# A change to a kernel

A Trainium2 kernel in Tile. Each change is traced through the code before it is run; then its result is given, and at the end why.

## The inputs

From the reference program:

~~~python
D_MODEL = 2048
BATCH = 1
SEQ = 256
DEPTH = 1
A_HEAD_DIM = 128
A_WIDTH = D_MODEL // 2
A_HEADS = A_WIDTH // A_HEAD_DIM
A_CHUNK = 64
B_HEAD_DIM = 128
B_WIDTH = D_MODEL // 2
B_HEADS = B_WIDTH // B_HEAD_DIM
Q_BLOCK = 128
D_FF = -(-(8 * D_MODEL) // (3 * 256)) * 256
N_IN = 4 * A_WIDTH + 3 * B_WIDTH + B_HEADS + 2 * D_MODEL
RMS_EPS = 1e-6
CHUNK = 64
N_META = 16
D_RWKV = 1024
RWKV_HEAD = 64
N_RWKV_HEADS = D_RWKV // RWKV_HEAD
D_DECAY_LORA = 64
D_AAA_LORA = 64
D_CONV = 1024
CONV_GROUP = 64
CONV_WIDTH = 3
LNX_EPS = 64e-5
RW_COLS = 4 * D_RWKV + D_DECAY_LORA + D_AAA_LORA
CV_COLS = 4 * D_CONV
IN_COLS = RW_COLS + CV_COLS
D_MIX = D_RWKV + D_CONV
_drawn_inputs = setup_inputs
def setup_inputs(seed=0):
    out = dict(first_inputs(seed))
    for name, value in second_inputs(seed + 1).items():
        if name != "x":
            out[name + "_2"] = value
    return out
def setup_inputs(seed=0):
    import zlib
    import numpy as np
    out = dict(_drawn_inputs(seed))
    spreads = {}
    factors = {'hgrn_norm_w': 4.455,
     'norm_mix_post': 2.983,
     'norm_ffn_pre': 3.057,
     'norm_ffn_post': 13.102,
     'w_lora_up_2': 5.448,
     'a0_2': 7.629,
     'k_k_2': 200.0,
     'k_a_2': 5.451,
     'lnx_g_2': 19.465,
     'lnx_b_2': 200.0,
     'b_fox_f': 5.033}
    for name, (base, spread) in spreads.items():
        noise = np.random.default_rng([zlib.crc32(name.encode()), seed]).standard_normal(out[name].shape)
        drawn = base * np.exp(spread * noise) if base else spread * noise
        out[name] = __import__('jax').numpy.asarray(drawn.astype(out[name].dtype))
    for name, factor in factors.items():
        out[name] = (out[name] * factor).astype(out[name].dtype)
    return out
~~~

## The kernel

This version passes the check below. Parts that the changes do not touch are left out, as marked.

~~~python
import math
from contextlib import ExitStack
import concourse.bass as bass
import concourse.tile as tile
from concourse import mybir
from concourse._compat import with_exitstack
from concourse.masks import make_identity
F32 = mybir.dt.float32
F32R = mybir.dt.float32r
U8 = mybir.dt.uint8
AF = mybir.ActivationFunctionType
ALU = mybir.AluOpType
AX = mybir.AxisListType
P = 128
D = 2048
S = 256
NM = 16
L = S + NM
KT = D // P
DFF = 5632
NH = 8
RMS_EPS = 1e-6
LNX_EPS = 64e-5
NEG = -1.0e30
WCH = 1024
EMH = math.exp(-0.5)
RATE2 = 1.2
def bc(ap, n):
    return ap.unsqueeze(len(ap.shape)).to_broadcast(list(ap.shape) + [n])
def bc_mid(ap, n):
    s = list(ap.shape)
    return ap.unsqueeze(1).to_broadcast([s[0], n] + s[1:])
# ... lines 33 to 41 left out
):
    nc = tc.nc
    pe, act, dve, pool = nc.tensor, nc.scalar, nc.vector, nc.gpsimd
    PSUM = bass.MemoryType.PSUM
    const = ctx.enter_context(tc.tile_pool(name="const", bufs=1))
    wpool = ctx.enter_context(tc.tile_pool(name="wpool", bufs=4))
    apool = ctx.enter_context(tc.tile_pool(name="apool", bufs=1))
    ps_acc = ctx.enter_context(tc.tile_pool(name="ps_acc", bufs=6, space=PSUM))
    ps_mix = ctx.enter_context(tc.tile_pool(name="ps_mix", bufs=2, space=PSUM))
    dram = ctx.enter_context(tc.tile_pool(name="dram", bufs=1, space=bass.MemoryType.DRAM))
    def acc_bank():
        b = ps_acc.tile([P, 512], F32, name="acc")
        return b
    def mix_bank():
        b = ps_mix.tile([P, 512], F32, name="mx")
        return b
    queue = []
    credit = [0.0]
    def step():
        while queue:
            try:
                return next(queue[0]) or 1.0
            except StopIteration:
                queue.pop(0)
        return 0.0
    def pump(n):
        credit[0] = min(credit[0] + n, n)
        with ExitStack() as es:
            if behind[0] is not None:
                for ins in splits[-1 - behind[0]]:
                    es.enter_context(tc.issue_after(ins.ins))
            while queue and credit[0] > 0.0:
                credit[0] -= step()
    def drain():
        while queue:
            step()
# ... lines 78 to 80 left out
    def split(hi, lo, src):
        return (
            act.copy(hi, src),
            dve.tensor_tensor(lo, src, hi.bitcast(F32), ALU.subtract),
        )
    AHEAD = 3
# ... lines 87 to 93 left out
    def plan_super(w2, c0, ncol, kts, ch=2):
        for k in range(0, len(kts), ch):
            plan.append((w2, kts[k], min(ch, len(kts) - k), c0, ncol))
    def plan_cols(w2, c0, ncol, kts, width=512, ch=2):
        for c in range(c0, c0 + ncol, width):
            plan_super(w2, c, min(width, c0 + ncol - c), kts, ch)
    def load_chunk():
        w2, k0, nk, c0, ncol = plan[pos[0]]
        pos[0] += 1
        st = wpool.tile([P, WCH], F32, name="st", bufs=3)
        n = nk * ncol
        nc.sync.dma_start(
            st[:, :n].rearrange("p (k n) -> p k n", n=ncol),
            w2[k0 * P:(k0 + nk) * P, c0:c0 + ncol].rearrange("(k p) n -> p k n", p=P),
        )
        loaded.append((st[:, :n], ncol))
    def issue_chunk():
# ... lines 111 to 116 left out
        else:
            wh, wl = (wpool.tile([P, WCH], F32R, name=name)[:, :st.shape[1]] for name in ("wh", "wl"))
# ... lines 119 to 123 left out
    def next_chunk(k0, c0, ncol):
        _, pk, nk, pc, pn = plan[pos[1]]
        assert (pk, pc, pn) == (k0, c0, ncol), (plan[pos[1]], k0, c0, ncol)
        pos[1] += 1
        while len(splits) < min(len(plan), pos[1] + AHEAD):
            issue_chunk()
        return nk, ready.pop(0)
# ... lines 131 to 157 left out
    def total(dst, ps):
        act.copy(dst, ps[:, 1, :])
        return dve.tensor_tensor(dst, ps[:, 0, :], dst, ALU.add)
    def scaled(dst, ps, row):
        total(dst, ps)
        dve.tensor_tensor(dst, dst, row, ALU.mult)
# ... lines 164 to 199 left out
    FC = 344
    OUT1_KT = list(range(8, 12)) + list(range(4)) + list(range(12, KT))
    OUT2_KT = list(range(4, 8))
    ALL_KT = list(range(KT))
# ... lines 204 to 224 left out
    ident = const.tile([P, P], F32)
    make_identity(nc, ident)
    ones = const.tile([P, P], F32)
    dve.memset(ones, 1.0)
    eps_t = const.tile([P, 2], F32)
# ... lines 230 to 232 left out
    kpool = ctx.enter_context(tc.tile_pool(name="kpool", bufs=1, side="right"))
    mixers = ExitStack()
    cb1 = mixers.enter_context(tc.tile_pool(name="cb1", bufs=1, side="right"))
    tpool = mixers.enter_context(tc.tile_pool(name="tpool", bufs=1, side="right"))
    def T(i, dt=F32):
        t = tpool.tile([P, 2048], dt, name=f"t{i}")
        return t
    def T8(i, dt=F32):
        return T(i, dt).rearrange("p (k t) -> p k t", t=S)
    def T4(i):
        return T(i, F32R).rearrange("p (k a t) -> p k a t", a=2, t=S)
    scr_stack = ExitStack()
    scr = scr_stack.enter_context(tc.tile_pool(name="scr", bufs=2, side="right"))
    x2d = x[0]
    prow = scr.tile([P, 2, P], F32, name="prow", tag="qe1", bufs=1)
    pcol = const.tile([P, 2, P], F32)
# ... lines 249 to 251 left out
    def add_rows(key, ap, g):
        n = ap.shape[0]
        nc.gpsimd.dma_start(prow[fill[g]:fill[g] + n, g, :], ap)
        rows[key] = (g, fill[g])
        fill[g] += n
    def r128(ap):
        return ap.rearrange("(n p) -> n p", p=P)
    def pv(key, i, n=1):
        g, o = rows[key]
        return pcol[:, g, o + i:o + i + n]
    def param_cols(g):
        b = mix_bank()
        pe.transpose(b[:, :P], prow[:, g, :], ident)
        dve.tensor_copy(pcol[:, g, :], b[:, :P])
    xt = [T(i) for i in (6, 7)]
    def load_x(c0, n):
        for tb in range(2):
            cs = slice(c0, c0 + n)
            nc.sync.dma_start(xt[tb][:, cs], x2d[tb * P:(tb + 1) * P, cs])
    pre_row = scr.tile([16, P], F32, name="pre_row", tag="qe0", bufs=1)
# ... lines 272 to 283 left out
    pre_col = cb1.tile([P, 16], F32)
# ... lines 285 to 287 left out
    def operand(n=S):
        t = apool.tile([P, KT, 2, n], F32R, name="opnd")
        return t
    def split_pair(t, src):
        return split(t[:, :, 0, :], t[:, :, 1, :], src)
    ah = operand()
    def x_pair(kp):
        b = mix_bank()
        for j in range(2):
            for tb in range(2):
                k = 2 * kp + j
                pe.transpose(
                    b[:, j * S + tb * P:j * S + (tb + 1) * P], xt[tb][:, k * P:(k + 1) * P], ident
                )
        bv = b.rearrange("p (k t) -> p k t", t=S)
        h = scr.tile([P, 2, S], F32, name="hq", tag="lg")
        dve.tensor_tensor(h, bv, bc(pre_col[:, 2 * kp:2 * kp + 2], S), ALU.mult)
        hold[:] = split_pair(ah[:, 2 * kp:2 * kp + 2], h)
# ... lines 306 to 310 left out
    def h_ops0(k):
        while x_pairs[0] < min(KT // 2, k // 2 + 3):
            x_pair(x_pairs[0])
            x_pairs[0] += 1
        return h_ops(k)
    def h_ops(k):
        return ah[:, k]
    def h_tok(k, tb):
        return ah[:, k]
    ssq = cb1.tile([P, 2], F32)
    rst = cb1.tile([P, 2], F32)
    rr1 = cb1.tile([P, S], F32, name="rr1")
    dg = cb1.tile([P, S], F32)
    dg_last = [None]
    def inv_norm(dst, src):
        q = act.activation(dst, src, AF.Sqrt, scale=1.0 / D, bias=eps_r)
        dve.reciprocal(dst, dst)
        return q
    def spread(r2):
        dg_last[0] = dve.tensor_tensor(
            dg.rearrange("p (b t) -> p b t", t=P), bc_mid(ident, 2), bc(r2, P), ALU.mult
        )
        b = mix_bank()
        pe.matmul(b[:, :S], ones, dg, start=True, stop=True)
        return b[:, :S]
    def token_sums(b, parts):
        for tb in range(2):
            for i, t in enumerate(parts):
                pe.matmul(
                    b[:, tb:tb + 1], t[:, tb * P:(tb + 1) * P], ones[:, 0:1],
                    start=i == 0, stop=i == len(parts) - 1,
                )
    def row_scales():
        xsq = T(2)
        for tb in range(2):
            act.activation(xsq, xt[tb], AF.Square, accum_out=ssq[:, tb:tb + 1])
            yield
        inv_norm(rst, ssq)
        for _ in range(2):
            yield
        act.copy(rr1, spread(rst))
# ... lines 352 to 355 left out
    bfox = cb1.tile([P, NH], F32)
# ... lines 357 to 365 left out
    cmask = cb1.tile([P, P], F32)
# ... lines 367 to 371 left out
    up_f = const.tile([P, P], F32)
# ... lines 373 to 377 left out
    LEVELS = [16, 8, 4, 2, 1]
    lmask = cb1.tile([P, len(LEVELS), P], U8)
    def block_upper(lev):
        nb = P // lev
        bd = scr.tile([P, P], F32, name="bd", tag="z")
# ... lines 383 to 394 left out
    def level_masks():
        prev = block_upper(32)
        for li, lev in enumerate(LEVELS):
            bd = block_upper(lev)
            mt = scr.tile([P, P], F32, name="mt", tag="pt")
# ... lines 400 to 409 left out
    e127 = cb1.tile([P, P], F32)
    pool.memset(e127, 0.0)
    pool.memset(e127[:, P - 1:P], 1.0)
    lbt = cb1.tile([P, 5, NH], F32)
    omu = const.tile([P, 33], F32)
    oka = const.tile([P, 8], F32)
# ... lines 416 to 431 left out
    def feat_section(c0, evac):
        for s in range(2):
            feat_super(c0 + 512 * s, 512, KT, h_ops0, S, lambda i, ps, s=s: evac(4 * s + i, ps))
# ... lines 435 to 439 left out
    fz = cb1.tile([P, 5, 2, NH], F32)
    def ev_bv(s, tb, ps):
        n = min(FC, 1024 - FC * s)
        act.activation(bv[:, tb, FC * s:FC * s + n], ps[:, :n], AF.Copy, scale=rst[:, tb:tb + 1])
        if n < FC:
            act.activation(fz[:, 0, tb, :], ps[:, n:], AF.Copy, scale=rst[:, tb:tb + 1])
# ... lines 446 to 452 left out
    def pipeline(stages, n):
        for t in range(n + len(stages) - 1):
            for i in reversed(range(len(stages))):
                if 0 <= t - i < n:
                    stages[i](t - i)
                    yield
    exp_last = [None]
    def fox():
# ... lines 461 to 468 left out
        for tb in range(2):
            pe.transpose(b[:NH, tb * P:(tb + 1) * P], fz[:, 4, tb, :], ident)
        fc = scr.tile([NH, 2, S], F32, name="fc", tag="qe0", bufs=1)
        dve.memset(fc[:, 0, :], 1.0)
        dve.tensor_tensor_scan(fc[:, 1, :], fc[:, 0, :], b[:NH, :S], 0.0, ALU.mult, ALU.add)
        fc_dram = dram.tile([NH, S], F32, name="fc_dram")
# ... lines 475 to 479 left out
        def scores(hd):
            b = banks[hd] = mix_bank()
            pe.matmul(b[:, 0:P], bq[:, hd, 0:P], bk[:, hd, 0:P], start=True, stop=True)
            pe.matmul(b[:, P:3 * P], bq[:, hd, P:S], bk[:, hd, :], start=True, stop=True)
        def maxima(hd):
            b = banks.pop(hd)
            lg = lgs[hd] = scr.tile([P, 3 * P], F32, name="lg", tag="lg")
# ... lines 487 to 490 left out
            st8 = sts[hd] = scr.tile([P, 8], F32, name="st8")
# ... lines 492 to 498 left out
        def normalise(hd):
            lg, st8 = lgs[hd], sts.pop(hd)
            dve.reciprocal(st8[:, 6:8], st8[:, 4:6])
            dve.tensor_scalar(lg[:, 0:P], lg[:, 0:P], st8[:, 6:7], None, ALU.mult)
            dve.tensor_scalar(lg[:, P:], lg[:, P:], st8[:, 7:8], None, ALU.mult)
        def turn(hd):
            lg = lgs.pop(hd)
            b = mix_bank()
            for j in range(3):
                pe.transpose(b[:, j * P:(j + 1) * P], lg[:, j * P:(j + 1) * P], ident)
            pt = pts[hd] = scr.tile([P, 3 * P], F32, name="pt", tag="pt")
            act.copy(pt, b[:, :3 * P])
        def values(hd):
            pt = pts.pop(hd)
            b = mix_bank()
            pe.matmul(b[:, :S], bv[:, 0, hd * P:(hd + 1) * P], pt[:, 0:S], start=True, stop=False)
            pe.matmul(b[:, P:S], bv[:, 1, hd * P:(hd + 1) * P], pt[:, S:], start=False, stop=True)
            act.copy(ob[:, hd, :], b[:, :S])
# ... lines 517 to 520 left out
    def ev_af(j, ps):
        sgn = scr.tile([P, S], F32, name="sgn", tag="pt")
        z = scr.tile([P, S], F32, name="z")
        scaled(z, ps, rr1)
        act.activation(ka[:, j, :], z, AF.Sigmoid, scale=-1.0)
        act.activation(sgn, z, AF.Sigmoid)
        pool.tensor_scalar(ka[:, j, :], ka[:, j, :], lbt[:, 4, j:j + 1], None, ALU.mult)
        pool.tensor_scalar(ba[:, j, :], sgn, lbt[:, 4, j:j + 1], lbt[:, 3, j:j + 1], ALU.mult, ALU.add)
    feat_section(1024, ev_af)
    def log_decay():
        for j in range(0, NH, 2):
            with tc.issue_after(exp_last[0].ins):
                act.activation(ba[:, j:j + 2, :], ba[:, j:j + 2, :], AF.Ln)
            yield
            for i in range(4):
                sl = ba[:, j + i // 2, (i % 2) * P:(i % 2 + 1) * P]
                dve.tensor_tensor_scan(sl, ones, sl, 0.0, ALU.mult, ALU.add)
# ... lines 538 to 543 left out
    def hgrn():
        qes = [scr.tile([P, 4, S], F32, name=f"qe{i}", bufs=1) for i in range(2)]
        kes = [scr.tile([P, 4, S], F32, name=f"ke{i}", bufs=1) for i in range(2)]
        sc8 = T(8)
        scs = sc8[:, :1024].rearrange("p (b h n) -> p b h n", b=2, h=4)
        scx = sc8[:, 1024:1536].rearrange("p (h n) -> p h n", h=4)
        for t in qes + kes + [scs]:
            pool.memset(t, 0.0)
        par = 0
        for g in range(2):
            hs = slice(4 * g, 4 * g + 4)
            bsc = None
            for lev in [128, 64, 32] + LEVELS:
                qe, ke = qes[par], kes[par]
                par ^= 1
                def v(t):
                    return t.rearrange("p h (n m) -> p (h n) m", m=2 * lev)
                bb, qq, kk = v(ba[:, hs, :]), v(aq[:, hs, :]), v(ka[:, hs, :])
                q2, k2 = v(qe), v(ke)
                nb = 4 * S // (2 * lev)
                anc = bb[:, :, lev - 1:lev]
                lo = slice(0, lev)
                hi = slice(lev, 2 * lev) if lev == 128 else slice(lev - 1, 2 * lev)
                if lev == 128:
                    act.activation(q2[:, :, hi], bb[:, :, hi], AF.Exp)
                else:
                    pool.tensor_tensor(
                        q2[:, :, hi], bb[:, :, hi], anc.to_broadcast([P, nb, lev + 1]), ALU.subtract
                    )
                    act.activation(q2[:, :, hi], q2[:, :, hi], AF.Exp)
                pool.tensor_tensor(k2[:, :, lo], anc.to_broadcast([P, nb, lev]), bb[:, :, lo], ALU.subtract)
                act.activation(k2[:, :, lo], k2[:, :, lo], AF.Exp)
                dve.tensor_tensor(q2[:, :, hi], q2[:, :, hi], qq[:, :, hi], ALU.mult)
                dve.tensor_tensor(k2[:, :, lo], k2[:, :, lo], kk[:, :, lo], ALU.mult)
                yield
                if lev == 128:
                    b = mix_bank()
                    for h in range(4):
                        pe.matmul(b[:, h * P:(h + 1) * P], ke[:, h, 0:P], qe[:, h, P:S], start=True, stop=True)
                    act.copy(scx, b.rearrange("p (h n) -> p h n", n=P))
                    yield
                    continue
                if lev >= 32:
                    for tb in range(2):
                        b = mix_bank()
                        b4 = b.rearrange("p (h n) -> p h n", n=P)
                        for n0 in range(0, P, 2 * lev):
                            r = slice(n0, n0 + lev)
                            c = slice(n0 + lev - 1, n0 + 2 * lev)
                            for h in range(4):
                                pe.matmul(
                                    b4[r, h, c], ke[:, h, tb * P + n0:tb * P + n0 + lev],
                                    qe[:, h, tb * P + c.start:tb * P + c.stop], start=True, stop=True,
                                )
                            act.copy(scs[r, tb, :, c], b4[r, :, c])
                    yield
                    continue
                li = LEVELS.index(lev)
                for tb in range(2):
                    ts = slice(tb * P, (tb + 1) * P)
                    b = mix_bank()
                    for h in range(4):
                        pe.matmul(b[:, h * P:(h + 1) * P], ke[:, h, ts], qe[:, h, ts], start=True, stop=True)
                    dve.copy_predicated(
                        scs[:, tb], bc_mid(lmask[:, li, :], 4), b.rearrange("p (h n) -> p h n", n=P)
                    )
                yield
            dk = scr.tile([P, 2, 4], F32, name="dk")
            dve.tensor_tensor(
                dk.rearrange("p b h -> p h b"), aq[:, hs, P - 1::P], ka[:, hs, P - 1::P], ALU.mult
            )
            b = mix_bank()
            pe.matmul(b[:, :8], e127, dk.rearrange("p b h -> p (b h)"), start=True, stop=True)
            dve.tensor_tensor(
                scs[:, :, :, P - 1], scs[:, :, :, P - 1], b[:, :8].rearrange("p (b h) -> p b h", h=4), ALU.add
            )
            yield
            for tb in range(2):
                b = mix_bank()
                for h in range(4):
                    o_ = b[:, h * P:(h + 1) * P]
                    hd = 4 * g + h
                    dsl = slice(hd * P, (hd + 1) * P)
                    if tb == 1:
                        pe.matmul(o_, scx[:, h, :], va[:, 0, dsl], start=True, stop=False)
                    pe.matmul(o_, scs[:, tb, h, :], va[:, tb, dsl], start=tb == 0, stop=True)
                st8 = scr.tile([P, 12], F32, name="hst")
                on = scr.tile([P, 4, P], F32, name="on", tag="lg")
                for h in range(4):
                    act.activation(on[:, h, :], b[:, h * P:(h + 1) * P], AF.Square, accum_out=st8[:, h:h + 1])
                hgrn_last[0] = act.activation(st8[:, 4:8], st8[:, 0:4], AF.Sqrt, scale=1.0 / P, bias=eps_r)
                dve.reciprocal(st8[:, 8:12], st8[:, 4:8])
                dve.tensor_tensor(on, b.rearrange("p (h n) -> p h n", n=P), bc(st8[:, 8:12], P), ALU.mult)
                yield
                b2 = mix_bank()
                for h in range(4):
                    pe.transpose(b2[:, h * P:(h + 1) * P], on[:, h, :], ident)
                ts = slice(tb * P, (tb + 1) * P)
                dve.scalar_tensor_tensor(
                    oa[:, hs, ts], b2.rearrange("p (h n) -> p h n", n=P), pv("hnw", 0),
                    ga_s[:, hs, ts], ALU.mult, ALU.mult,
                )
                yield
    queue.append(hgrn())
    for s in range(2):
        tok_super(
            2048 + 512 * s, ALL_KT, h_tok,
            lambda tb, ps, h, s=s: act.activation(
                va[:, tb, 512 * s:512 * s + 512], ps, AF.Copy, scale=rst[:, tb:tb + 1]
            ),
        )
    def ev_ag(j, ps):
        z = scr.tile([P, S], F32, name="z")
        scaled(z, ps, rr1)
        act.activation(ga_s[:, j, :], z, AF.Sigmoid)
        pool.tensor_tensor(ga_s[:, j, :], ga_s[:, j, :], z, ALU.mult)
    feat_section(3072, ev_ag)
    def cols(s, n=512):
        return slice(n * s, n * s + n)
    gb_t = [T(0), T(1)]
    for s in range(4):
        tok_super(
            9224 + 512 * s, ALL_KT, h_tok,
            lambda tb, ps, h, s=s: act.activation(gb_t[tb][:, cols(s)], ps, AF.Copy, scale=rst[:, tb:tb + 1]),
        )
    up = {}
    def pre_b():
        up["b"] = [T4(3), T4(5)]
        for q in range(4):
            ks = slice(2 * q, 2 * q + 2)
            split_pair(up["b"][q // 2][:, 2 * (q % 2):2 * (q % 2) + 2], ob[:, ks, :])
            yield
            g = gb_t[q // 2][:, cols(q % 2, 1024)]
            with tc.issue_after(hgrn_last[0].ins):
                act.activation(g, g, AF.Sigmoid)
            yield
    drain()
    queue.append(pre_b())
    ga_t = [T(2), T(8)]
    def ev_ga(s, tb, ps):
        with tc.issue_after(hgrn_last[0].ins):
            act.activation(ga_t[tb][:, cols(s)], ps, AF.Sigmoid, scale=rst[:, tb:tb + 1])
# ... lines 686 to 688 left out
    def pre_a():
        for q in range(4):
            ks = slice(2 * q, 2 * q + 2)
            split_pair(up["a"][q // 2][:, 2 * (q % 2):2 * (q % 2) + 2], oa[:, ks, :])
            yield
    def up_ops(key):
        return lambda k, tb: up[key][k // 4][:, k % 4]
# ... lines 696 to 698 left out
    def ev_ub(s, tb, ps):
        g = gb_t[tb][:, cols(s)]
        dve.tensor_tensor(g, g, ps, ALU.mult)
# ... lines 702 to 705 left out
    scr = scr_stack.enter_context(tc.tile_pool(name="scr2", bufs=2, side="right"))
    mg = [T4(i) for i in (3, 4, 5, 6)]
    xr = [T(7), T(9)]
    for tb in range(2):
        nc.scalar.dma_start(xr[tb], x2d[tb * P:(tb + 1) * P, :])
    def row_of(vec):
        t = T(10)
        nc.gpsimd.dma_start(t, vec.partition_broadcast(P))
        return t
    wrow = row_of(norm_mix_post[0])
    def turn4(src):
        b = mix_bank()
        for i in range(4):
            pe.transpose(b[:, i * P:(i + 1) * P], src[:, i * P:(i + 1) * P], ident)
        return b.rearrange("p (k t) -> p k t", t=P)
    def tok(tb, c0=0):
        return slice(c0 + tb * P, c0 + tb * P + P)
    def ev_merge(s, tb, ps):
        t = ga_t[tb][:, cols(s)]
        dve.tensor_tensor(t, t, ps, ALU.mult)
        pool.tensor_tensor(t, t, gb_t[tb][:, cols(s)], ALU.add)
        queue.append(turn_merged(s, tb))
    def turn_merged(s, tb):
        b = turn4(ga_t[tb][:, cols(s)])
        split(mg[s][:, :, 0, tok(tb)], mg[s][:, :, 1, tok(tb)], b)
        yield
    for s in range(4):
        tok_super(512 * s, ALL_KT[:8], up_ops("a"), lambda tb, ps, h, s=s: ev_merge(s, tb, ps))
    def norm_join(yw, wrow, gkey, opnd, col0, sxx_in, sxx_out):
        sy = cb1.tile([P, 2, 6], F32, name="sy")
        sq = cb1.tile([P, 2, 8], F32, name="sq")
        rt = cb1.tile([P, 2], F32, name="rt")
        def ev(tb, i, ps):
            j = scr.tile([P, 512], F32, name="junk", bufs=2)
# ... lines 740 to 753 left out
        def products(tb, i):
            j = scr.tile([P, 512], F32, name="junk", bufs=2)
            act.activation(j, yw(tb, i), AF.Square, accum_out=sq[:, tb, i:i + 1])
            j = scr.tile([P, 512], F32, name="junk2", bufs=1)
            dve.scalar_tensor_tensor(
                j, yw(tb, i), 1.0, xr[tb][:, cols(i)], ALU.mult, ALU.mult, accum_out=sq[:, tb, 4 + i:5 + i]
            )
        joined = [0, 0]
        turned = [0, 0]
        def join(tb):
            c = joined[tb]
            joined[tb] += 1
            if c == 3:
                products(tb, 3)
            x_ = xr[tb][:, cols(c)]
            return dve.scalar_tensor_tensor(x_, yw(tb, c), rt[:, tb:tb + 1], x_, ALU.mult, ALU.add)
        def turn(tb):
            c = turned[tb]
            turned[tb] += 1
            if joined[tb] <= c:
                join(tb)
            b = turn4(xr[tb][:, cols(c)])
            for i in range(4):
                k = 4 * c + i
                hi, lo = (opnd[:, k, a, tok(tb, col0)] for a in range(2))
                act.activation(hi, b[:, i, :], AF.Copy, scale=pv(gkey, k))
                dve.scalar_tensor_tensor(lo, b[:, i, :], pv(gkey, k), hi.bitcast(F32), ALU.mult, ALU.subtract)
        def need(k, tb, ahead=2):
            while turned[tb] <= min(3, (k + ahead) // 4):
                turn(tb)
        def sums():
            while min(turned) < 4:
                yield
            tot = scr.tile([P, 2, 2], F32, name="tot", bufs=1)
            dve.tensor_reduce(tot[:, 0, :], sq[:, :, 0:4], AX.X, ALU.add)
            dve.tensor_reduce(tot[:, 1, :], sq[:, :, 4:8], AX.X, ALU.add)
            dve.tensor_tensor(sxx_out, rt, tot[:, 0, :], ALU.mult)
            dve.scalar_tensor_tensor(sxx_out, tot[:, 1, :], 2.0, sxx_out, ALU.mult, ALU.add)
            dve.tensor_tensor(sxx_out, sxx_out, rt, ALU.mult)
            dve.tensor_tensor(sxx_out, sxx_out, sxx_in, ALU.add)
        return ev, join, turn, need, sums
    ssq1 = cb1.tile([P, 2], F32)
    ssq2 = cb1.tile([P, 2], F32)
    rst2 = cb1.tile([P, 2], F32)
    rst3 = cb1.tile([P, 2], F32)
# ... lines 799 to 803 left out
    def ev_o(s, tb, ps):
        ev(tb, s, ps)
        if s == 3:
            for _ in range(2):
                join(tb)
    def early(what, key, ci):
        if what == "tail" and key[0] == 1 and ci == 1:
            turn(0)
        if what == "head" and key[0] == 0 and ci == 1:
            turn(1)
# ... lines 814 to 820 left out
    def scale2():
        yield from sums()
        inv_norm(rst2, ssq1)
        yield
    hid = {}
    def hid_at(k):
        if k // 8 not in hid:
            hid[k // 8] = T8((3, 4, 5, 6, 2, 8)[k // 8])
        return hid[k // 8][:, k % 8]
    def f_ops(k, tb):
        need(k, tb)
        return fo[:, k]
    def turn_hid(s, tb, t):
        b = turn4(t)
        k = 4 * s
        hid_at(k)
        act.copy(hid[k // 8][:, k % 8:k % 8 + 4, tok(tb)], b)
        yield
    for s in range(DFF // 512):
        sg = {}
        def ev_gate(tb, ps, h):
            sg[tb] = scr.tile([P, 512], F32, name="sg")
            act.activation(sg[tb], ps, AF.Silu, scale=rst2[:, tb:tb + 1])
        def ev_hid(tb, ps, h):
            t = scr.tile([P, 512], F32, name="ht")
            dve.scalar_tensor_tensor(t, ps, rst2[:, tb:tb + 1], sg[tb], ALU.mult, ALU.mult)
            queue.append(turn_hid(s, tb, t))
# ... lines 848 to 854 left out
    rr3 = const.tile([P, L], F32)
    mrow = T(0)[:NM, :]
    msc = scr.tile([P, 4, S], F32, name="msc", tag="hh", bufs=3)
# ... lines 858 to 873 left out
    HN = DFF // P // 2
    hq = {}
    hpos = [0]
    def hid_ops(k, tb, s):
        p = HN * s + k // 2
        while hpos[0] < min(2 * HN, p + 2):
            c = hpos[0] % HN
            hq[hpos[0]] = scr.tile([P, 2, 2, S], F32R, name="hh", bufs=3)
            hid_at(2 * c)
            split_pair(hq[hpos[0]], hid[c // 4][:, 2 * (c % 4):2 * (c % 4) + 2, :])
            hpos[0] += 1
        return hq[p][:, k % 2]
# ... lines 886 to 892 left out
    def ev_down(s, tb, ps, h):
        ev(tb, 2 * s + h, ps)
        if s == 1 and h == 1:
            for _ in range(2):
                join(tb)
    def early_down(what, key, ci):
        if key == (1, 1) and ci == 0:
            turn(0)
# ... lines 901 to 905 left out
    def scale3():
        yield from sums()
        inv_norm(rst3, ssq2)
        act.copy(rr3[:, NM:], spread(rst3))
        yield
    def x_ops0(k):
        for tb in range(2):
            need(k, tb)
        return xo[:, k]
    queue.append(scale3())
    def x_ops(t0):
        return lambda k: xo[:, k, :, t0:]
    def ev_shift(dst, mi, ps, t0, z=None):
        n = L - t0
        if z is None:
            z = rw.tile([P, L], F32, name="z", bufs=2)
# ... lines 922 to 931 left out
    def sec(c0, t0, evac):
        feat_super(c0, 512, KT, x_ops(t0), L - t0, evac)
    def k_proj(hf, ops, z):
        kT = kpool.tile([P, 4, L], F32, name="k")
        feat_super(1024 + 512 * hf, 512, KT, ops, L,
                   lambda i, ps: ev_shift(kT[:, i, :], 8 + 4 * hf + i, ps, 0, z()))
        return kT
    x2_dram = dram.tile([2, 2, P, 1024], F32, name="x2tok")
    def keep_residual():
        for hf in range(2):
            for tb in range(2):
                nc.scalar.dma_start(x2_dram[tb, hf], xr[tb][:, 1024 * hf:1024 * hf + 1024])
        yield
    queue.append(keep_residual())
    lt = kpool.tile([P, L], F32, name="lt")
    z_scr = lambda: scr.tile([P, L], F32, name="z", tag="junk", bufs=2)
    def ev_lora(i, ps):
        ev_shift(lt, 32, ps, 0, z_scr())
        act.activation(lt[0:64, :], lt[0:64, :], AF.Tanh)
# ... lines 951 to 956 left out
    mixpool = b2stack.enter_context(tc.tile_pool(name="mixpool", bufs=1, side="right"))
    mixt = mixpool.tile([P, KT, S], F32, name="mixt")
    rwstack = ExitStack()
    rw = rwstack.enter_context(tc.tile_pool(name="rw", bufs=1, side="right"))
    def r4(name, n=L, tag=""):
        t = rw.tile([P, 4, L], F32, name=name, tag=tag or name)
        return t[:, :, :n]
    def conv_half(hf):
        u = rw.tile([P, 4, S + 2], F32, name="u")
        n = S + 2
        def ev_c(i, ps):
            dve.tensor_tensor(u[:, i, :], ps, rr3[:, T14:], ALU.mult)
        def ev_h(i, ps):
            z = rw.tile([P, L], F32, name="z", bufs=2)
            f = 4 * hf + i
            o = mixt[:, 8 + f, :]
            dve.tensor_tensor(z[:, :n], ps, rr3[:, T14:], ALU.mult)
            dve.tensor_tensor(u[:, i, :], u[:, i, :], z[:, :n], ALU.mult)
            act.activation(o, u[:, i, 2:], AF.Copy, scale=pv("conv2", f))
            dve.scalar_tensor_tensor(o, u[:, i, 1:n - 1], pv("conv1", f), o, ALU.mult, ALU.add)
            dve.scalar_tensor_tensor(o, u[:, i, 0:n - 2], pv("conv0", f), o, ALU.mult, ALU.add)
        def ev_g(i, ps):
            z = rw.tile([P, L], F32, name="z", bufs=2)
            g = rw.tile([P, S], F32, name="g", bufs=2)
            o = mixt[:, 8 + 4 * hf + i, :]
            scaled(z[:, :S], ps, rr3[:, NM:])
            act.activation(g, z[:, :S], AF.Sigmoid)
            dve.tensor_tensor(z[:, :S], z[:, :S], o, ALU.mult)
            dve.tensor_tensor(o, z[:, :S], g, ALU.mult)
        def ev_b(i, ps):
            g = rw.tile([P, S], F32, name="g", bufs=2)
            o = mixt[:, 8 + 4 * hf + i, :]
            scaled(g, ps, rr3[:, NM:])
            dve.tensor_tensor(o, o, g, ALU.mult)
# ... lines 991 to 995 left out
    def r_proj(hf):
        rT = r4("r", S)
        sec(512 * hf, T14, lambda i, ps: ev_shift(rT[:, i, :], 4 * hf + i, ps, T14))
        return rT
    def v_proj(hf):
        vf = rw.tile([P, 48 + 4 * L], F32, name="v")
        pool.memset(vf[:, 0:48], 0.0)
        vT = vf[:, 48:].rearrange("p (a t) -> p a t", t=L)
        sec(2048 + 512 * hf, 0, lambda i, ps: ev_shift(vT[:, i, :], 16 + 4 * hf + i, ps, 0))
        return vT, vf
    def g_proj(hf):
        def ev(i, ps):
            g = rw.tile([P, S], F32, name="g", bufs=2)
            f = 4 * hf + i
            ev_shift(mixt[:, f, :], 24 + f, ps, T14)
            act.activation(g, mixt[:, f, :], AF.Sigmoid)
            dve.tensor_tensor(mixt[:, f, :], mixt[:, f, :], g, ALU.mult)
        sec(3072 + 512 * hf, T14, ev)
    def c64(t, pi):
        return t.rearrange("p a (c t) -> p a c t", t=64)[:, :, pi::2, :]
    def rwkv(hf, kT, src):
        f0 = 4 * hf
        ARm = rw.tile([P, 4, 32], F32, name="ARm")
        BKm = rw.tile([P, 4, 64], F32, name="BKm")
        vm = rw.tile([P, 4, 64], F32, name="vm")
        for t in (ARm, BKm, vm):
            pool.memset(t, 0.0)
        sw = r4("sw")
        aa = r4("a")
        for j in range(4):
            f = f0 + j
            b = mix_bank()
            pe.matmul(b[:, :L], wlu[0:64, f * P:(f + 1) * P], lt[0:64, :], start=True, stop=True)
            act.activation(sw[:, j, :], b[:, :L], AF.Sigmoid, bias=wa0[:, f:f + 1])
            b = mix_bank()
            pe.matmul(b[:, :L], wlu[64:P, f * P:(f + 1) * P], lt[64:P, :], start=True, stop=True)
            act.activation(aa[:, j, :], b[:, :L], AF.Sigmoid, bias=wa0[:, 8 + f:9 + f])
            yield 0.7
        kk = r4("kk")
        tmp = r4("tmp")
        for j in range(4):
            act.activation(tmp[:, j, :], kT[:, j, :], AF.Square, scale=pv("k_k", f0 + j))
        for j in range(4):
            dve.tensor_tensor_scan(sw[:, j, :], rmask, sw[:, j, :], 0.0, ALU.mult, ALU.add)
        yield 1.4
        for j in range(4):
            b = mix_bank()
            pe.matmul(b[:, :L], bd64, tmp[:, j, :], start=True, stop=True)
            dve.tensor_scalar(tmp[:, j, :], b[:, :L], 1e-24, None, ALU.max)
        yield 1.6
        act.activation(tmp, tmp, AF.Ln)
        yield 0.6
        act.activation(tmp, tmp, AF.Exp, scale=-0.5)
        yield 0.6
        ein = r4("ein")
        act.activation(ein, sw, AF.Exp, scale=-EMH)
        for j in range(4):
            dve.scalar_tensor_tensor(kk[:, j, :], kT[:, j, :], pv("k_k", f0 + j), tmp[:, j, :], ALU.mult, ALU.mult)
        yield 1.7
        act.activation(sw, sw, AF.Exp, scale=EMH)
        eneg = sw
        for j in range(4):
            f = f0 + j
            dve.tensor_scalar(tmp[:, j, :], aa[:, j, :], pv("k_a", f), oka[:, f:f + 1], ALU.mult, ALU.add)
        dve.tensor_tensor(kT, kT, tmp, ALU.mult)
        yield 0.6
        dve.tensor_tensor(aa, kk, aa, ALU.mult)
        yield 1.3
        AR = rw.tile([P, 2, 4, 2, 2, 64], F32, name="AR")
        BK = rw.tile([P, 2, 4, 2, 2, 64], F32, name="BK")
# ... lines 1066 to 1068 left out
        for pi in range(2):
# ... lines 1070 to 1075 left out
        for pi in range(2):
            dve.tensor_tensor(AR[:, pi, :, :, 1 - pi, :], c64(rT, pi), c64(em, pi), ALU.mult)
        for j in range(4):
            act.activation(tmp[:, j, :S], rT[:, j, :], AF.Copy, scale=pv("r_k", f0 + j))
        yield 1.3
        for pi in range(2):
            dve.tensor_tensor(BK[:, pi, :, :, pi, :], c64(aa[:, :, NM:], pi), c64(nm_, pi), ALU.mult)
            dve.tensor_tensor(BK[:, pi, :, :, 1 - pi, :], c64(kT[:, :, NM:], pi), c64(nm_, pi), ALU.mult)
            if pi == 0:
                dve.tensor_tensor(tmp[:, :, :S], tmp[:, :, :S], kT[:, :, NM:], ALU.mult)
            yield 1.3
        dve.tensor_tensor(BKm[:, :, 0:NM], aa[:, :, :NM], eneg[:, :, :NM], ALU.mult)
        dve.tensor_tensor(BKm[:, :, 32:32 + NM], kT[:, :, :NM], eneg[:, :, :NM], ALU.mult)
        SS = rw.tile([P, 2, 4, 2, 2, P], F32, name="SS")
        SSm = rw.tile([64, 8, 32], F32, name="SSm")
        nd = dram.tile([72, 32, 32], F32, name="nd")
        xd = dram.tile([72, 1024], F32, name="xd")
        for pi in range(2):
            for pp in range(2):
                bs = [mix_bank(), mix_bank()]
                for i in range(4):
                    p, cp = 2 * pp + i // 2, i % 2
                    for h in range(2):
                        q = slice(64 * h, 64 * h + 64)
                        pe.matmul(
                            bs[h][:, i * P:(i + 1) * P],
                            BK[q, pi, p, cp].rearrange("p a t -> p (a t)"),
                            AR[q, pi, p, cp].rearrange("p a t -> p (a t)"),
                            start=True, stop=True,
# ... lines 1105 to 1132 left out
        decs = rw.tile([P, 4, 4], F32, name="decs")
# ... lines 1134 to 1147 left out
        X = r4("X", tag="kk").rearrange("p a t -> p (a t)")[:72, :1024].rearrange("p (s t) -> p s t", t=32)
        XT = r4("XT", tag="tmp").rearrange("p a t -> p (a t)")[:72, :1024].rearrange("p (s t) -> p s t", t=32)
        pool.memset(X, 0.0)
        pool.memset(X.rearrange("p s t -> p (s t)")[:, ::33], 1.0)
        BKt = rw.tile([P, 2, 4, 2, P], F32, name="BKt")
        BKmt = r4("BKmt", P, tag="ein")[:64]
        UV = rw.tile([P, 2, 4, 2, P], F32, name="UV")
        UVm = rw.tile([64, 4, P], F32, name="UVm")
        def turn_values(i):
            b = mix_bank()
            n = P if i < 2 else 64
            for p in range(4):
                pe.transpose(b[0:n, p * P:(p + 1) * P], vf[:, p * L + P * i:p * L + P * i + n], ident)
            bv3 = b.rearrange("p (a t) -> p a t", t=P)
            if i > 0:
                act.copy(UV[0:64, 1, :, i - 1, :], bv3[0:64])
            if i < 2:
                act.copy(UV[64:P, 0, :, i, :], bv3[64:P])
        def turn_meta(src_t, dst, r):
            b = mix_bank()
            for p in range(4):
                pe.transpose(b[0:64, p * P:(p + 1) * P], src_t[:, p, :], ident)
            act.copy(dst[r], b[r, :].rearrange("p (a t) -> p a t", t=P))
        def turn_keys(pi, hp):
            b = mix_bank()
            for i in range(4):
                p, cp = 2 * hp + i // 2, i % 2
                pe.transpose(b[:, i * P:(i + 1) * P], BK[:, pi, p, cp].rearrange("p a t -> p (a t)"), ident)
            act.copy(
                BKt[:, pi, 2 * hp:2 * hp + 2].rearrange("p a c t -> p (a c) t"),
                b.rearrange("p (a t) -> p a t", t=P),
            )
        turns = [lambda i=i: turn_values(i) for i in range(3)]
        turns += [lambda: turn_meta(vm, UVm, slice(32, 64)), lambda: turn_meta(BKm, BKmt, slice(0, 64))]
        turns += [lambda pi=pi, hp=hp: turn_keys(pi, hp) for pi in range(2) for hp in range(2)]
        turns.pop(0)()
# ... lines 1184 to 1198 left out
        TT = rw.tile([P, 16, 64], F32, name="TT", tag="v")
        TTm = rw.tile([32, 8, 32], F32, name="TTm")
        DD = r4("DD", tag="a").rearrange("p a t -> p (a t)")[:, :1024].rearrange("p (s t) -> p s t", t=64)
        pool.memset(TT, 0.0)
        yield 1.1
        nc.scalar.dma_start(xd, X.rearrange("p s t -> p (s t)"))
        while turns:
            turns.pop(0)()
        src["turned"] = True
        yield 1.1
        yield 1.1
# ... lines 1210 to 1212 left out
        for pi in range(2):
            for g in range(2):
                r0 = 64 * pi + 32 * g
                blk = 16 * (2 * pi + g)
                nc.scalar.dma_start(TT[r0:r0 + 32, :, 32 * g:32 * g + 32], xdv[:, blk:blk + 16, :])
        yield 1.1
        yield 1.1
        yield 1.1
        Z = r4("Z", P, tag="kk")
        Zd = r4("Zd", P, tag="tmp")
        pool.memset(Z, 0.0)
        Rm = rw.tile([32, 512], F32, name="Rm", tag="s2", bufs=2)
        b = mix_bank()
        for i in range(8):
            p, h = i // 2, i % 2
            pe.matmul(
                b[0:32, i * 64:(i + 1) * 64], SSm[32:64, i, :], UVm[32:64, p, 64 * h:64 * h + 64],
                start=True, stop=True,
            )
        act.activation(Rm, b[0:32, :], AF.Copy, scale=-1.0)
        yield
        yield
        dve.transpose(DD.rearrange("p a t -> p (a t)"), TT.rearrange("p a t -> p (a t)"))
        b = mix_bank()
        for i in range(8):
            pe.matmul(
                b[0:32, i * 64:(i + 1) * 64], TTm[:, i, :], Rm[:, i * 64:(i + 1) * 64], start=True, stop=True
            )
        act.copy(UVm[0:32].rearrange("p a t -> p (a t)"), b[0:32, :])
        yield
        QQ = rw.tile([P, 512], F32, name="QQ", tag="s2", bufs=2)
        b = mix_bank()
        for pi in range(2):
            a = 64 * pi
            for i in range(16):
                p, cp, h = i // 4, (i // 2) % 2, i % 2
                pe.matmul(
                    b[a + 32:a + 64, i * 32:(i + 1) * 32],
                    SS[a:a + 32, pi, p, cp, h, a + 32:a + 64], DD[a:a + 32, i, 0:32],
                    start=True, stop=True,
                )
            act.copy(QQ[a + 32:a + 64, :], b[a + 32:a + 64, :])
        yield
        b = mix_bank()
        for i in range(8):
            p, h = i // 2, i % 2
            q = slice(64 * h, 64 * h + 64)
            pe.matmul(
                b[q, p * P + 64 * h:p * P + 64 * h + 64], BKmt[:, p, q], UVm[:, p, q], start=True, stop=True
            )
        for h in range(2):
            q = slice(64 * h, 64 * h + 64)
            act.copy(Z[q, :, q], b[q, :].rearrange("p (a t) -> p a t", t=P)[:, :, q])
        yield
        b = mix_bank()
        for pi in range(2):
            a = 64 * pi
            for i in range(16):
                pe.matmul(
                    b[a:a + 32, i * 32:(i + 1) * 32],
                    QQ[a + 32:a + 64, i * 32:(i + 1) * 32], TT[a + 32:a + 64, i, 32:64],
                    start=True, stop=True,
                )
            act.activation(
                TT[a:a + 32, :, 32:64], b[a:a + 32, :].rearrange("p (i t) -> p i t", t=32), AF.Copy, scale=-1.0
            )
        yield
        Y = r4("Y", tag="a").rearrange("p a t -> p (a t)")[:, :1024].rearrange("p (c a t) -> p c a t", c=2, t=P)
        def group_norm(cp):
            yv = Y[:, cp].rearrange("p a (h t) -> p (a h) t", t=64)
            ls = rw.tile([P, 3, 8], F32, name="ls")
            yq = r4("yq", tag="sw").rearrange("p a t -> p (a t)")[:, :512].rearrange("p (g t) -> p g t", t=64)
            dve.tensor_reduce(ls[:, 0, :], yv, AX.X, ALU.add)
            dve.tensor_scalar(ls[:, 0, :], ls[:, 0, :], 1.0 / 64, None, ALU.mult)
            dve.tensor_tensor(yv, yv, bc(ls[:, 0, :], 64), ALU.subtract)
            act.activation(yq, yv, AF.Square)
            yield
            dve.tensor_reduce(ls[:, 1, :], yq, AX.X, ALU.add)
            act.activation(ls[:, 2, :], ls[:, 1, :], AF.Sqrt, scale=1.0 / 64, bias=eps_t[:, 1:2])
            dve.reciprocal(ls[:, 2, :], ls[:, 2, :])
            dve.tensor_tensor(yv, yv, bc(ls[:, 2, :], 64), ALU.mult)
# ... lines 1294 to 1296 left out
            for p in range(4):
                pe.transpose(b[:, p * P:(p + 1) * P], Y[:, cp, p, :], swap)
            yn = r4("yn", P, tag="ein")
            for p in range(4):
                f = f0 + p
                act.activation(
                    yn[:, p, :], b[:, p * P:(p + 1) * P], AF.Identity, scale=pv("lnx_g", f), bias=pv("lnx_b", f)
                )
            yield
            ts = slice(cp * P, (cp + 1) * P)
            dve.tensor_tensor(yn, yn, bon[:, :, ts], ALU.add)
            mo = mixt[:, f0:f0 + 4, ts]
            dve.tensor_tensor(mo, mo, yn, ALU.mult)
            yield
        norm0 = group_norm(0)
        for c in range(4):
            cp, pi = c // 2, c % 2
            a, o = 64 * pi, 64 * (1 - pi)
            ra, ro = slice(a, a + 64), slice(o, o + 64)
            b = mix_bank()
            b3 = b.rearrange("p (a t) -> p a t", t=P)
            for p in range(4):
                pe.matmul(b3[:, p, :], AR[:, pi, p, cp].rearrange("p a t -> p (a t)"), Z[:, p, :], start=p == 0, stop=False)
            for p in range(4):
                for h in range(2):
                    e = slice(64 * h, 64 * h + 64)
                    pe.matmul(
                        b3[ra, p, e], SS[ro, pi, p, cp, h, a:a + 64], UV[ro, pi, p, cp, e],
                        start=False, stop=p == 3 and h == 1,
                    )
            R = rw.tile([P, 4, P], F32, name="R", tag="s2", bufs=2)
            act.activation(R[ra], b3[ra], AF.Copy, scale=-1.0)
            if c < 3:
                for h in range(2):
                    q = slice(64 * h, 64 * h + 64)
                    dve.tensor_tensor(Zd[q, :, q], Z[q, :, q], bc(decs[q, :, c], 64), ALU.mult)
            if c >= 2:
# ... lines 1334 to 1337 left out
            for p in range(4):
                for h in range(2):
                    e = slice(64 * h, 64 * h + 64)
                    pe.matmul(b23[ra, p, e], TT[ra, 4 * p + 2 * cp + h, :], R[ra, p, e], start=True, stop=True)
            act.copy(UV[ra, pi, :, cp, :], b23[ra])
            if c >= 2:
                next(norm0)
# ... lines 1345 to 1366 left out
    prow2 = rw.tile([16, P], F32, name="prow2")
# ... lines 1368 to 1371 left out
    wa0 = rw.tile([P, 16], F32, name="wa0")
    dve.tensor_copy(wa0, b[:, :16])
    rmask = rw.tile([P, L], F32, name="rmask")
# ... lines 1375 to 1377 left out
    bd64 = rw.tile([P, P], F32, name="bd64")
# ... lines 1379 to 1381 left out
    swap = rw.tile([P, P], F32, name="swap")
    dve.tensor_copy(swap[:, 0:64], ident[:, 64:P])
    dve.tensor_copy(swap[:, 64:P], ident[:, 0:64])
    mk = rw.tile([P, 2, P], F32, name="mk")
    for h in range(2):
        q = slice(64 * h, 64 * h + 64)
        for pi in range(2):
# ... lines 1389 to 1391 left out
    mkm = rw.tile([64, 32], F32, name="mkm")
# ... lines 1393 to 1395 left out
    wlu = rw.tile([P, 1024], F32, name="wlu")
# ... lines 1397 to 1416 left out
    x0 = [rw.tile([P, 2, 2, S], F32R, name="x0", tag="wlu"), rw.tile([P, 4, 2, S], F32R, name="x1", tag="BK")]
# ... lines 1418 to 1421 left out
    def mix_ops(k):
        if k not in OUT1_KT:
            return mo[:, k]
        i = OUT1_KT.index(k)
        while done[0] < min(12, i // 2 * 2 + 6):
            j = OUT1_KT[done[0]]
            split_pair(mo[:, j:j + 2], mixt[:, j:j + 2, :])
            done[0] += 2
        return mo[:, k] if i >= N0 else x0[0][:, i] if i < 2 else x0[1][:, i - 2]
    xt2 = [mixt[:, 8:12, :], mixt[:, 12:16, :], mixt[:, 0:4, :], rw.tile([P, 4, S], F32, name="x3", tag="u")]
    def x_cols(tb, s):
        return xt2[2 * tb + s // 2][:, 2 * (s % 2):2 * (s % 2) + 2, :].rearrange("p a t -> p (a t)")
    def ev_part(s, tb, ps):
        if s == 0 and tb == 0:
            for i in range(4):
                nc.scalar.dma_start(xt2[i].rearrange("p a t -> p (a t)"), x2_dram[i // 2, i % 2])
        dve.tensor_tensor(x_cols(tb, s), x_cols(tb, s), ps, ALU.add)
# ... lines 1439 to 1443 left out
    gfr = rw.tile([P, D], F32, name="gfr", tag="AR")
    nc.gpsimd.dma_start(gfr, norm_f_g.partition_broadcast(P))
    fs = rw.tile([P, 2, 8], F32, name="fs")
    def ev_out(s, tb, ps):
        xs = x_cols(tb, s)
        dve.tensor_tensor(xs, xs, ps, ALU.add)
        sqj = rw.tile([P, 512], F32, name="sqj", tag="s2", bufs=2)
        act.activation(sqj, xs, AF.Square, accum_out=fs[:, tb, s:s + 1])
        if s < 2 + tb:
            pool.tensor_tensor(xs, xs, gfr[:, 512 * s:512 * s + 512], ALU.mult)
# ... lines 1454 to 1474 left out
    for tb in range(2):
# ... lines 1476 to 1489 left out
_INS = [
# ... lines 1491 to 1496 left out
_OUT_SHAPE = (1, S, D)
def kernel(**inputs):
# ... lines 1499 to 1503 left out
    for name in _INS:
        a = _np.ascontiguousarray(inputs[name])
        arrays[f"in_{name}_dram"] = a
        args.append(
            nc.dram_tensor(f"in_{name}_dram", a.shape, mybir.dt.from_np(a.dtype), kind="ExternalInput").ap()
        )
    args.append(nc.dram_tensor("out_0_dram", _OUT_SHAPE, F32, kind="ExternalOutput").ap())
# ... lines 1511 to 1515 left out
~~~

## The check

Each version is built for the chip and then run in the instruction-level simulator with its race detector on. The run must end, and the outputs must be finite and agree with the reference within bounds. A version can fail by a data race, a semaphore race, a deadlock, NaN or inf, wrong values, a read of memory that it has not written, or a refusal by the build. The simulator fills memory that was never written with NaN and refuses most reads of bytes that still belong to an earlier tile. Tile gives a tile its slot at its first write; tiles of one tag take their slots in the order in which the code first writes them, while other ready work may be reordered; a deadlock over slots is found when the kernel is built.

## Change 1, to the kernel above

~~~diff
--- before.py
+++ after.py
@@ -602,11 +602,21 @@
                 for tb in range(2):
                     ts = slice(tb * P, (tb + 1) * P)
                     b = mix_bank()
+                    b4 = b.rearrange("p (h n) -> p h n", n=P)
+                    def asking(t):
+                        return t.rearrange("p (n m) -> p n m", m=2 * lev)[:, :, lev - 1:]
                     for h in range(4):
-                        pe.matmul(b[:, h * P:(h + 1) * P], ke[:, h, ts], qe[:, h, ts], start=True, stop=True)
-                    dve.copy_predicated(
-                        scs[:, tb], bc_mid(lmask[:, li, :], 4), b.rearrange("p (h n) -> p h n", n=P)
-                    )
+                        for i in range(0, P, 64):
+                            ks = slice(tb * P + i, tb * P + i + 64)
+                            pe.matmul(
+                                asking(b4[i:i + 64, h, i:i + 64]), ke[:, h, ks], asking(qe[:, h, ks]),
+                                start=True, stop=True,
+                            )
+                    for i in range(0, P, 64):
+                        r = slice(i, i + 64)
+                        dve.copy_predicated(
+                            scs[r, tb, :, r], bc_mid(lmask[r, li, r], 4), b4[r, :, r]
+                        )
                 yield
             dk = scr.tile([P, 2, 4], F32, name="dk")
             dve.tensor_tensor(
@@ -1024,12 +1034,12 @@
         aa = r4("a")
         for j in range(4):
             f = f0 + j
-            b = mix_bank()
-            pe.matmul(b[:, :L], wlu[0:64, f * P:(f + 1) * P], lt[0:64, :], start=True, stop=True)
-            act.activation(sw[:, j, :], b[:, :L], AF.Sigmoid, bias=wa0[:, f:f + 1])
-            b = mix_bank()
-            pe.matmul(b[:, :L], wlu[64:P, f * P:(f + 1) * P], lt[64:P, :], start=True, stop=True)
-            act.activation(aa[:, j, :], b[:, :L], AF.Sigmoid, bias=wa0[:, 8 + f:9 + f])
+            bs = [mix_bank(), mix_bank()]
+            for i in range(2):
+                r = slice(64 * i, 64 * i + 64)
+                pe.matmul(bs[i][:, :L], wlu[r, f * P:(f + 1) * P], lt[r, :], start=True, stop=True)
+            act.activation(sw[:, j, :], bs[0][:, :L], AF.Sigmoid, bias=wa0[:, f:f + 1])
+            act.activation(aa[:, j, :], bs[1][:, :L], AF.Sigmoid, bias=wa0[:, 8 + f:9 + f])
             yield 0.7
         kk = r4("kk")
         tmp = r4("tmp")
@@ -1241,17 +1251,19 @@
         act.copy(UVm[0:32].rearrange("p a t -> p (a t)"), b[0:32, :])
         yield
         QQ = rw.tile([P, 512], F32, name="QQ", tag="s2", bufs=2)
-        b = mix_bank()
-        for pi in range(2):
-            a = 64 * pi
-            for i in range(16):
-                p, cp, h = i // 4, (i // 2) % 2, i % 2
+        bs = [mix_bank(), mix_bank()]
+        for i in range(16):
+            p, cp, h = i // 4, (i // 2) % 2, i % 2
+            for pi in range(2):
+                a = 64 * pi
                 pe.matmul(
-                    b[a + 32:a + 64, i * 32:(i + 1) * 32],
+                    bs[pi][a + 32:a + 64, i * 32:(i + 1) * 32],
                     SS[a:a + 32, pi, p, cp, h, a + 32:a + 64], DD[a:a + 32, i, 0:32],
                     start=True, stop=True,
                 )
-            act.copy(QQ[a + 32:a + 64, :], b[a + 32:a + 64, :])
+        for pi in range(2):
+            r = slice(64 * pi + 32, 64 * pi + 64)
+            act.copy(QQ[r, :], bs[pi][r, :])
         yield
         b = mix_bank()
         for i in range(8):
@@ -1264,17 +1276,19 @@
             q = slice(64 * h, 64 * h + 64)
             act.copy(Z[q, :, q], b[q, :].rearrange("p (a t) -> p a t", t=P)[:, :, q])
         yield
-        b = mix_bank()
-        for pi in range(2):
-            a = 64 * pi
-            for i in range(16):
+        bs = [mix_bank(), mix_bank()]
+        for i in range(16):
+            for pi in range(2):
+                a = 64 * pi
                 pe.matmul(
-                    b[a:a + 32, i * 32:(i + 1) * 32],
+                    bs[pi][a:a + 32, i * 32:(i + 1) * 32],
                     QQ[a + 32:a + 64, i * 32:(i + 1) * 32], TT[a + 32:a + 64, i, 32:64],
                     start=True, stop=True,
                 )
+        for pi in range(2):
+            r = slice(64 * pi, 64 * pi + 32)
             act.activation(
-                TT[a:a + 32, :, 32:64], b[a:a + 32, :].rearrange("p (i t) -> p i t", t=32), AF.Copy, scale=-1.0
+                TT[r, :, 32:64], bs[pi][r, :].rearrange("p (i t) -> p i t", t=32), AF.Copy, scale=-1.0
             )
         yield
         Y = r4("Y", tag="a").rearrange("p a t -> p (a t)")[:, :1024].rearrange("p (c a t) -> p c a t", c=2, t=P)
~~~

### Trace

1. The hunks, in order.
- Hunk 1, `hgrn`, levels `lev` in 16, 8, 4, 2, 1: each head's full [128,128] matmul becomes two [64 x 64] matmuls whose output and moving operand pass through `asking`; `copy_predicated` is split into two 64-partition halves. It touches one `mx` bank per `tb`, `ke`, `qe`, `scs`, `lmask`.
- Hunk 2, `rwkv` LoRA: both `mx` banks are taken first, two matmuls run, then two sigmoids into `sw`, `aa`.
- Hunk 3, `QQ`: one bank becomes `bs[0]`, `bs[1]`, `pi` becomes the inner loop, and the copies follow all matmuls.
- Hunk 4, `TT[.., 32:64]`: the same reshaping, reading `QQ` and `TT`.

2. Hunk 1, shapes. `b4[i:i + 64, h, i:i + 64]` is [64, 64]; `asking` views it as [64, 64/(2·lev), 2·lev] and keeps `[:, :, lev - 1:]`, that is lev+1 columns per group.
- lev=16: 2 groups of 32, columns 15..31 and 47..63, 34 written of 64.
- lev=4: 8 groups of 8, columns 3..7 of each, 40 written.
- lev=2: 16 groups of 4, columns 1..3 of each, 48 written.
- lev=1: 32 groups of 2, `[0:]`, all 64 written.
The moving operand `asking(qe[:, h, ks])` has the same free shape on 128 partitions, and `ke[:, h, ks]` is [128, 64], so M=64 and the output has 64 partitions. The shapes agree.

3. Hunk 1, legality. For i=0 the output starts at PSUM partition 0, for i=64 at partition 64, while both operands start at SBUF partition 0. These are column tiles (0,0) and (0,64) of one row tile. The Trainium skill, PSUM — Partial Sum Buffer, states that different column tiles may access one bank at once on disjoint partitions and that only different row tiles collide. The output is fp32 in PSUM, 34 to 64 columns, inside one bank. No collision arises between these matmuls.

4. Hunk 1, written-bits. Is a result lost when the next `start=True` clears the bank's bits? Every matmul has `start=True, stop=True`; the clear touches bits and not data, and nothing accumulates afterwards. Head h writes columns 128·h+i onward, disjoint from the other heads, so all results stay.

5. Hunk 1, operand contents. `qe` is read at columns lev−1..2·lev−1 of each group, exactly `hi = slice(lev - 1, 2 * lev)`, written at this level; `ks` starts at a multiple of 64, which 2·lev ≤ 32 divides. `ke` is read on all 64 columns, of which only `lo` is fresh; the rest was set by `pool.memset(t, 0.0)` over `qes + kes + [scs]` or by an earlier level, so it is written and finite.

6. Hunk 1, the read of PSUM. The reader is
`dve.copy_predicated(scs[r, tb, :, r], bc_mid(lmask[r, li, r], 4), b4[r, :, r])`,
whose data operand names all 64 columns of each diagonal block, for four heads. Who wrote those bytes under this tile? `b = mix_bank()` is a new tile each `tb`, and its only writers are the eight strided matmuls. At the first trip, g=0, lev=16, tb=0, r=0..63, h=0, columns 0..14 and 32..46 of partitions 0..63 are not written: 30 columns of 64, bytes 0..59 and 128..187 of the bank row. For r=64..127 the gaps are at columns 64..78 and 96..110 of each head. The old code wrote the full [128,128] block of each head, so its read was covered. No memset of `b` is added.

7. Whose bytes are in the gaps? `ps_mix` has 2 slots of tag `mx`. The two tiles before are those of lev=32, or of other pumped work, and many full-bank users such as `x_pair` (`b[:, j * S + tb * P: ...]`, all 512 columns) came earlier. The gap bytes therefore belong to earlier tiles. The mask decides which elements are stored into `scs`, but the access pattern `b4[r, :, r]` is unmasked and covers the gaps. The simulator refuses most reads of bytes that still belong to an earlier tile, so this read is likely refused at the first small level. The same gap recurs at lev=8 (7 columns per group of 16), lev=4 (3 of 8) and lev=2 (1 of 4); only lev=1 is covered. How `CopyPredicated` fetches masked-off elements on the chip, the Trainium skill does not say.

8. Would the values be right past that point? The lines that build `lmask` in `block_upper` and `level_masks` are left out. The printed `hi` shows that only columns lev−1..2·lev−1 of `qe` are fresh at a level, which are the columns the new matmuls produce, and groups of at most 32 lie inside the 64-wide diagonal blocks. So the printed lines show no value fault apart from the uncovered read.

9. Operand partitions of the predicated copy. `scs[r]`, `lmask[r]` and `b4[r]` all start at partition 0 or all at 64; one tensor input is in PSUM. Both are within the VectorE rules. The neighbours on VectorE are the two halves themselves, which write disjoint partitions of `scs`.

10. Hunk 2. For each j, `bs[0]` gets rows 0:64 of `wlu` and `lt`, `bs[1]` rows 64:128, L=272 columns each. Two row tiles now run back to back, in separate banks, so no collision. Both slots of `mx` are held, and is there a slot cycle? Readers of the earlier tiles precede in program order, and no `yield` lies between allocation and the sigmoids. Bias columns `f` and `8 + f` pair with `sw` and `aa` as before.

11. Hunk 3. pi=0 has operands at partitions 0..31 and output `bs[0][32:64]`; pi=1 has operands at 64..95 and output `bs[1][96:128]`. i=0 writes columns 0..31, i=15 columns 480..511, so all 512 are covered. The copies read `r` = 32..63 and 96..127 of the matching bank, fully written. `bs[0]` needs the older `Rm` bank, freed by `act.activation(Rm, ...)`; `bs[1]` needs the bank freed by the `UVm[0:32]` copy. Both readers come earlier.

12. Hunk 4. pi=0 reads `QQ[32:64]`, `TT[32:64, i, 32:64]` into `bs[0][0:32]`; pi=1 reads partitions 96..127 into `bs[1][64:96]`. The writes `TT[0:32, :, 32:64]` and `TT[64:96, :, 32:64]` are on partitions that these matmuls do not read, and they follow all of them. Each bank has one row tile, and its 512 columns are written on the partitions read.

13. Weighing. Hunks 2 to 4 close on separate banks and full coverage. Hunk 1 builds legal operands as far as the printed lines show, but `copy_predicated` reads `b4[r, :, r]` where `asking` left lev−1 columns per group unwritten. This holds on every schedule and is met in `hgrn` at lev=16, long before `rwkv`. The forecast is a refused read of PSUM bytes belonging to an earlier tile; a pass would need the masked-off elements not to count as read.

Verdict before the run: it reads memory that it has not written, or goes out of bounds (chance of passing: 14 in 100).

### Result

The version read memory that it had not written, or went out of bounds.

~~~text
RuntimeError: Attempt to read data for psum tensor mx_3105 (id: 89) accessed memory that's potentially conflicting with
  - mx_374 (line 56, id: 14)
  - mx_2525 (line 56, id: 68)
  - mx_2762 (line 56, 
~~~

## Trying a fix

Step 6 found it: mx_3105 is the tile being read, and the conflicting mx_374, mx_2525 and mx_2762 (cut list) are earlier tiles from line 56, mix_bank. The read must name only the lev+1 columns per group that asking writes; that keeps the narrowed matmuls.

~~~diff
--- before.py
+++ after.py
@@ -606,4 +606,6 @@
                     def asking(t):
                         return t.rearrange("p (n m) -> p n m", m=2 * lev)[:, :, lev - 1:]
+                    def asking4(t):
+                        return t.rearrange("p h (n m) -> p h n m", m=2 * lev)[:, :, :, lev - 1:]
                     for h in range(4):
                         for i in range(0, P, 64):
@@ -616,5 +618,5 @@
                         r = slice(i, i + 64)
                         dve.copy_predicated(
-                            scs[r, tb, :, r], bc_mid(lmask[r, li, r], 4), b4[r, :, r]
+                            asking4(scs[r, tb, :, r]), bc_mid(asking(lmask[r, li, r]), 4), asking4(b4[r, :, r])
                         )
                 yield
~~~

Output, mask and data now all have shape [64, 4, 64/(2·lev), lev+1], and the data are exactly the columns that the eight matmuls write, so no gap is read. Skipped columns should be masked off, since qe is not fresh there, though the mask's lines are left out. The new risk is three free dimensions in copy_predicated; tensor_tensor already takes such views, through `c64`, in the calls that write AR and BK. Hunks 2 to 4 cover what they read, so a pass is likely. Chance of passing: 85 in 100.

The patched version passed the check.

The run confirms that the read now matches the bytes that `asking` writes, and that `dve.copy_predicated` takes three free dimensions; the patched version was not run on a chip. The patch cures the uncovered read and gives up no part of the change. That the skipped columns are masked off rests on left-out `lmask` lines, as the forecast said. Dropping `asking` from the matmuls should also mend it, since each would then write its whole 64-column block; it would keep the 64-wide blocks and undo the narrowing inside them. No run tested hunks 2 to 4 alone.

## Why change 1 failed

The deciding rule is the simulator's, stated by the check: it refuses most reads of bytes that still belong to an earlier tile; and, as this run shows, a `copy_predicated` data read is among them, whatever its mask later discards. Before the change, `pe.matmul(b[:, h * P:(h + 1) * P], ...)` filled every column that the copy named.

Likely only the checker objects. The Trainium skill, PSUM — Partial Sum Buffer, states that bytes a matmul does not write keep old data and stay readable.

The trace in hindsight. Steps 6 and 7 decided it, and their counts hold: at lev=16, 30 of 64 columns are unwritten, bytes 0..59 and 128..187 for h=0 on partitions 0..63.

The result settles the doubt in step 13: the simulator counts the gap elements as read. The message does not print the level, so lev=16 stays likely. The patched version keeps the strided matmuls and the three `rwkv` hunks, and its pass supports steps 2 to 5 and 10 to 12 in the simulator. Step 8 rested on left-out `lmask` lines and said so; the pass agrees with it.

To carry over. When a matmul's PSUM output is narrowed or strided, compare each reader's full access pattern with the partitions and columns written under that tile. A mask on `copy_predicated` does not excuse the unwritten columns in the simulator.
